# A change to a kernel

A Trainium2 kernel in Tile. Each change is traced through the code before it is run; then its result is given, and at the end why.

## The inputs

From the reference program:

~~~python
D_MODEL = 1024
BATCH = 1
SEQ = 256
DEPTH = 2
D_MIX = D_MODEL
CONV_CH = D_MIX // 2
SGU_CH = D_MIX - CONV_CH
CONV_GROUPS = 8
SGU_HEADS = 4
SGU_HEAD_DIM = SGU_CH // SGU_HEADS
CONV_WIDTH = 31
CHUNK = 128
D_IN = 2 * CONV_CH + 2 * SGU_CH
D_FF = 2816
N_EXPERTS = 8
TOP_K = 2
N_DENSE = (DEPTH + 1) // 2
N_MOE = DEPTH // 2
EPS = 1e-6
kernel_name = "hybrid_conv_gmlp_moe_block"
_drawn_inputs = setup_inputs
def setup_inputs(seed: int = 0) -> dict:
    key = jax.random.key(seed)
    ks = jax.random.split(key, 24)
    nrm = lambda k, shp, s: jax.random.normal(k, shp, jnp.float32) * s
    L = DEPTH
    return {
        "x": nrm(ks[0], (BATCH, SEQ, D_MODEL), 1.0),
        "norm_mix": 1.0 + nrm(ks[1], (L, D_MODEL), 0.05),
        "w_in": nrm(ks[2], (L, D_MODEL, D_IN), D_MODEL ** -0.5),
        "conv_w": nrm(ks[3], (L, CONV_WIDTH, 1, CONV_CH), CONV_WIDTH ** -0.5),
        "conv_b": nrm(ks[4], (L, CONV_CH), 0.02),
        "conv_ng": 1.0 + nrm(ks[5], (L, CONV_CH), 0.05),
        "conv_nb": nrm(ks[6], (L, CONV_CH), 0.02),
        "sgu_ng": 1.0 + nrm(ks[7], (L, SGU_CH), 0.05),
        "sgu_nb": nrm(ks[8], (L, SGU_CH), 0.02),
        "sgu_w": nrm(ks[9], (L, SGU_HEADS, CHUNK, CHUNK), CHUNK ** -0.5),
        "sgu_b": 1.0 + nrm(ks[10], (L, SGU_HEADS, CHUNK), 0.1),
        "w_out": nrm(ks[11], (L, D_MIX, D_MODEL), D_MIX ** -0.5),
        "norm_ffn": 1.0 + nrm(ks[12], (L, D_MODEL), 0.05),
        "ffn_wg": nrm(ks[13], (N_DENSE, D_MODEL, D_FF), D_MODEL ** -0.5),
        "ffn_wu": nrm(ks[14], (N_DENSE, D_MODEL, D_FF), D_MODEL ** -0.5),
        "ffn_wd": nrm(ks[15], (N_DENSE, D_FF, D_MODEL), D_FF ** -0.5),
        "moe_router": nrm(ks[16], (N_MOE, D_MODEL, N_EXPERTS), D_MODEL ** -0.5),
        "moe_wg": nrm(ks[17], (N_MOE, N_EXPERTS, D_MODEL, D_FF), D_MODEL ** -0.5),
        "moe_wu": nrm(ks[18], (N_MOE, N_EXPERTS, D_MODEL, D_FF), D_MODEL ** -0.5),
        "moe_wd": nrm(ks[19], (N_MOE, N_EXPERTS, D_FF, D_MODEL), D_FF ** -0.5),
        "norm_final": 1.0 + nrm(ks[20], (D_MODEL,), 0.05),
    }
def setup_inputs(seed=0):
    import zlib
    import numpy as np
    out = dict(_drawn_inputs(seed))
    spreads = {}
    factors = {'conv_nb': 3.632, 'sgu_nb': 3.929}
    for name, (base, spread) in spreads.items():
        noise = np.random.default_rng([zlib.crc32(name.encode()), seed]).standard_normal(out[name].shape)
        drawn = base * np.exp(spread * noise) if base else spread * noise
        out[name] = __import__('jax').numpy.asarray(drawn.astype(out[name].dtype))
    for name, factor in factors.items():
        out[name] = (out[name] * factor).astype(out[name].dtype)
    return out
~~~

## The kernel

This version passes the check below. Parts that the changes do not touch are left out, as marked.

~~~python
from contextlib import ExitStack
import concourse.bass as bass
import concourse.tile as tile
from concourse import mybir
from concourse._compat import with_exitstack
F32 = mybir.dt.float32
F32R = mybir.dt.float32r
I32 = mybir.dt.int32
AF = mybir.ActivationFunctionType
OP = mybir.AluOpType
AX = mybir.AxisListType
PSUM = bass.MemoryType.PSUM
P = 128
S = 256
NT = 2
D = 1024
KD = D // P
C = 512
NC4 = C // P
W = 31
PAD = W - 1
FF = 2816
KF = FF // P
E = 8
EPS = 1e-6
CHUNKS = [(0, 512), (512, 512), (1024, 512), (1536, 512), (2048, 512), (2560, 256)]
# ... lines 27 to 39 stand in the diff
    tc: tile.TileContext,
    x, norm_mix, w_in, conv_w, conv_b, conv_ng, conv_nb, sgu_ng, sgu_nb, sgu_w, sgu_b,
    w_out, norm_ffn, ffn_wg, ffn_wu, ffn_wd, moe_router, moe_wg, moe_wu, moe_wd, norm_final,
    out,
):
    nc = tc.nc
    V = nc.vector
    A = nc.scalar
    G = nc.gpsimd
    T = nc.tensor
    consts = ctx.enter_context(tc.tile_pool(name="consts", bufs=1))
    rawp = ctx.enter_context(tc.tile_pool(name="raw", bufs=RAW_BUFS))
    splitp = ctx.enter_context(tc.tile_pool(name="split", bufs=SPLIT_BUFS))
    mmp = ctx.enter_context(tc.tile_pool(name="mm", bufs=6, space=PSUM))
    trp = ctx.enter_context(tc.tile_pool(name="tr", bufs=2, space=PSUM))
    xs = consts.tile([P, NT, D], F32, name="xs")
    xv = x[0].rearrange("(t p) d -> p t d", p=P)
    for h in range(2):
        nc.sync.dma_start(xs[:, :, h * 512:(h + 1) * 512], xv[:, :, h * 512:(h + 1) * 512])
    def mm_tile(name):
        return mmp.tile([P, 512], F32, name=name, tag="mm")
    def tr_tile(name="ptr"):
        return trp.tile([P, 512], F32, name=name, tag="tr")
    units = []
    def col_units(w, c0, n, native=()):
        wv = w.rearrange("(k p) f -> p k f", p=P)
        per = 2048 // n
        ids = []
        for k0 in range(0, KD, per):
# ... lines 69 to 72 left out
    def row_units(w, k0, k1, native=False):
        wv = w.rearrange("(k p) f -> p k f", p=P)
        ids = []
# ... lines 76 to 80 left out
    plan = {}
    for l in range(2):
        for hf in range(2):
            plan[l, "gate", hf] = col_units(w_in[l], 512 + hf * 256, 256, NATIVE[l][f"gate{hf}"])
            plan[l, "a", hf] = col_units(w_in[l], hf * 256, 256, NATIVE[l][f"a{hf}"])
        for nm, c0 in (("v", 1536), ("u", 1024)):
# ... lines 87 to 89 left out
        if l == 0:
            for ci, (c0, n) in enumerate(CHUNKS):
                plan["fg", ci] = col_units(ffn_wg[0], c0, n)
                plan["fu", ci] = col_units(ffn_wu[0], c0, n)
            plan["fd"] = row_units(ffn_wd[0], 0, KF)
    for e in range(E):
        for ci, (c0, n) in enumerate(CHUNKS):
# ... lines 97 to 124 stand in the diff
        return ready.pop(i)
    bulk, side = [], []
    pace = dict(left=0.0, hold=0)
    def pop():
        if side and (pace["hold"] <= 0 or not bulk):
            cost, fn, pace["hold"] = side.pop(0)
        else:
            cost, fn = bulk.pop(0)
            pace["hold"] -= 1
        pace["left"] -= cost
        fn()
    def step(us):
        pace["left"] += us
        while (bulk or side) and pace["left"] > 0:
            pop()
        if not (bulk or side):
            pace["left"] = min(pace["left"], 0.0)
    done = set()
    def mark(name):
        return (0.0, lambda: done.add(name), 0)
    def need(name):
        while name not in done:
            pop()
        done.discard(name)
    def spend(us):
        pace["left"] -= us
    def flush():
        while bulk or side:
            pop()
        pace["left"] = 0.0
    def passes(bank, n, w, lo, xs_, c, t, first, last):
        sl = slice(t * P, (t + 1) * P)
        if lo is None:
            T.matmul(bank, xs_[2][:, c, sl], w, start=first, stop=last)
        else:
            T.matmul(bank, xs_[0][:, c, sl], w, start=first, stop=False)
            T.matmul(bank, xs_[0][:, c, sl], lo, start=False, stop=False)
            T.matmul(bank, xs_[1][:, c, sl], w, start=False, stop=last)
    def proj(ids, n, xs_, banks, mid=None):
        k = 0
        for j, i in enumerate(ids):
            hi, lo = unit(i)
            for q in range((2048 if lo is None else 1024) // n):
                for t, b in enumerate(banks):
                    ws = slice(q * n, (q + 1) * n)
                    passes(b[:, :n], n, hi[:, ws], None if lo is None else lo[:, ws], xs_, k, t, k == 0, k == KD - 1)
                k += 1
                step(len(banks) * n * (4 if lo is None else 3) / 2400)
            if mid is not None and j in mid:
                mid[j]()
    def down(ids, k0, as_, banks, first, last, mid=None, tail=0):
        k = k0
        nh = len(ids) - tail
        held = []
# ... lines 179 to 214 left out
    ident = consts.tile([P, P], F32, name="ident")
# ... lines 216 to 218 left out
    trim = consts.tile([P, P], F32, name="trim")
# ... lines 220 to 224 left out
    blk = consts.tile([P, P], F32, name="blk")
# ... lines 226 to 228 left out
    cen = consts.tile([P, P], F32, name="cen")
# ... lines 230 to 240 left out
    vt = consts.tile([P, 64], F32, name="vt")
    cwt = consts.tile([P, 2, W * NC4], F32, name="cwt")
    ps = tr_tile()
# ... lines 244 to 251 left out
    nc.scalar.dma_start(gfin, bass.AP(tensor=norm_final.tensor, offset=norm_final.offset, ap=[[0, P], [1, D]]))
    iot = consts.tile([P, P], F32, name="iot")
    gffn = consts.tile([P, D], F32, name="gffn")
    nc.scalar.dma_start(gffn, bass.AP(tensor=norm_ffn.tensor, offset=norm_ffn.offset + D, ap=[[0, P], [1, D]]))
# ... lines 256 to 266 left out
    smallp = ctx.enter_context(tc.tile_pool(name="small", bufs=2))
    def rsqrt_ops(o, v, n):
# ... lines 269 to 276 left out
        ops = [init, guess]
# ... lines 278 to 286 left out
    xp = tc.alloc_tile_pool(name="xt", bufs=1, side="right")
    class Stage:
        def __init__(self, g0, full, split=True):
            self.g0, self.full, self.split = g0, full, split
        def begin(self):
            self.xh = xp.tile([P, KD, S], F32R, name="xh") if self.split else None
            self.xl = xp.tile([P, KD, S], F32R, name="xl") if self.split else None
# ... lines 294 to 302 stand in the diff
                ps = transpose_pair(xs, k2)
                src += [(2 * k2 + q, ps[:, q * S:(q + 1) * S]) for q in range(2)]
            if self.split:
                for k, ps in src:
                    A.activation(self.xh[:, k], ps, AF.Copy, scale=vt[:, self.g0 + k:self.g0 + k + 1])
                for k, ps in src:
                    V.scalar_tensor_tensor(self.xl[:, k], ps, vt[:, self.g0 + k:self.g0 + k + 1], self.xh[:, k].bitcast(F32),
                                           op0=OP.mult, op1=OP.subtract)
                spend(1.6)
            if self.full:
                for k, ps in src:
                    g = vt[:, self.g0 + k:self.g0 + k + 1]
                    if dve:
                        V.tensor_scalar(self.xf[:, k], ps, g, None, op0=OP.mult)
                    else:
                        A.activation(self.xf[:, k], ps, AF.Copy, scale=g)
        def squares(self, h, pool):
            for t in range(NT):
# ... lines 321 to 327 stand in the diff
        def rstd(self):
            for op in self.rstd_ops():
                op()
        def second(self, pool):
            self.quad(1)
            self.squares(1, pool)
            self.pace_rstd()
        def pace_rstd(self):
            side.extend((0.2, op, 0) for op in self.rstd_ops())
            side.append(mark("r"))
    def transpose_pair(src, k2):
        ps = tr_tile()
        for q in range(2):
            for t in range(NT):
                T.transpose(ps[:, q * S + t * P:q * S + (t + 1) * P], src[:, t, (2 * k2 + q) * P:(2 * k2 + q + 1) * P], ident)
        return ps
    def residual(bk, h):
        for t in range(NT):
            sl = slice(h * 512, (h + 1) * 512)
            V.tensor_tensor(xs[:, t, sl], xs[:, t, sl], bk[t][h], op=OP.add)
    def handover(bk, nxt, pool):
        def right():
            residual(bk, 1)
            nxt.squares(0, pool)
        return dict(left=lambda: residual(bk, 0), half=lambda: nxt.quad(0), right=right)
    def split_ps(h, l, ps):
        A.activation(h, ps, AF.Copy)
        V.tensor_sub(l, ps, h.bitcast(F32))
    def mixer(l, sg, nxt):
# ... lines 357 to 362 stand in the diff
            cpad = pool.tile([P, NC4, PAD + S], F32, name="cpad")
            G.memset(cpad[:, :, :PAD], 0.0)
            sig = pool.tile([P, NT, C], F32, name="sig")
            cg = pool.tile([P, NT, C], F32, name="cg")
            u = pool.tile([P, NT, C], F32, name="u")
            v = pool.tile([P, NT, C], F32, name="v")
# ... lines 369 to 543 stand in the diff
            A.activation(sg[:, :n], pg[:, :n], AF.Silu)
            V.tensor_tensor(sg[:, :n], sg[:, :n], pu[:, :n], op=OP.mult)
        else:
            A.activation(sg[:, :n], pg[:, :n], AF.Silu, scale=g_scale)
            V.scalar_tensor_tensor(sg[:, :n], pu[:, :n], g_scale, sg[:, :n], op0=OP.mult, op1=OP.mult)
        return sg
    def dense(sg, nxt):
        with ExitStack() as c2:
            pool = c2.enter_context(tc.tile_pool(name="ffn", bufs=1))
            xt, r = sg.t, sg.r
            ah = pool.tile([P, KF, S], F32R, name="ah")
            al = pool.tile([P, KF, S], F32R, name="al")
            def transposes(ci, sgs):
                c0, n = CHUNKS[ci]
                for j2 in range(n // 256):
                    ps = tr_tile()
                    for q in range(2):
                        for t in range(NT):
                            o = j2 * 256 + q * P
                            T.transpose(ps[:, q * S + t * P:q * S + (t + 1) * P], sgs[t][:, o:o + P], ident)
                    k = c0 // P + j2 * 2
                    split_ps(ah[:, k:k + 2], al[:, k:k + 2], ps.rearrange("p (c s) -> p c s", c=2))
# ... lines 566 to 574 stand in the diff
                proj(plan["fu", ci], n, xt, pu)
                pend = (ci, [act_unit(pool, n, pg[t], pu[t], r[:, t:t + 1], "sg") for t in range(NT)])
            bk = [[mm_tile("pd") for _ in range(2)] for _ in range(NT)]
            ids = plan["fd"]
            down(ids[:4], 0, (ah, al), bk, True, False)
            transposes(*pend)
            down(ids[4:], 4, (ah, al), bk, False, True, handover(bk, nxt, pool), 4)
    def moe(sg):
        with ExitStack() as c2:
# ... lines 584 to 588 left out
            gate = pool.tile([P, NT, E], F32, name="gate")
# ... lines 590 to 595 left out
            g12 = pool.tile([P, 2, NT], F32, name="g12")
            cmax = pool.tile([P, 1], F32, name="cmax")
            rank = pool.tile([P, NT, E], F32, name="rank")
            sel = pool.tile([P, NT, E], F32, name="sel")
            lg = pool.tile([P, NT, E], F32, name="lg")
# ... lines 601 to 607 stand in the diff
                for t in range(NT):
                    V.tensor_tensor(xg_[:, t, cs], xs[:, t, cs], gffn[:, cs], op=OP.mult)
            sg.rstd()
            pl = tr_tile("plog")
            for t in range(NT):
                for k in range(KD):
# ... lines 614 to 768 left out
            def finish(t):
                ms = smallp.tile([P, 2], F32, name="fms")
                va = smallp.tile([P, 2], F32, name="fva")
                rf = smallp.tile([P, 1], F32, name="frs")
                for h2 in range(2):
                    sl = slice(h2 * 512, (h2 + 1) * 512)
                    sq = pool.tile([P, 512], F32, name="fsq", tag="msg", bufs=4)
# ... lines 776 to 779 left out
                for h2 in range(2):
                    sl = slice(h2 * 512, (h2 + 1) * 512)
                    V.scalar_tensor_tensor(xs[:, t, sl], xs[:, t, sl], rf, gfin[:, sl], op0=OP.mult, op1=OP.mult)
                    nc.sync.dma_start(ov[:, t, sl], xs[:, t, sl])
            for t in range(NT):
                finish(t)
    def manual(on):
        return tc.manual_schedule() if on else ExitStack()
    stages = [Stage(0, True), Stage(16, False), Stage(8, True), Stage(24, True, False)]
    with manual(MANUAL[0]), tc.tile_pool(name="start", bufs=1) as pool:
        stages[0].quad(0)
        unit_next()
        stages[0].quad(1)
        unit_next()
        unit_next()
        for h in range(2):
            stages[0].squares(h, pool)
        stages[0].pace_rstd()
    with manual(MANUAL[1]):
        mixer(0, stages[0], stages[1])
    with manual(MANUAL[2]):
        dense(stages[1], stages[2])
    with manual(MANUAL[3]):
        mixer(1, stages[2], stages[3])
    with manual(MANUAL[4]):
        moe(stages[3])
_INS = ["x", "norm_mix", "w_in", "conv_w", "conv_b", "conv_ng", "conv_nb", "sgu_ng", "sgu_nb", "sgu_w", "sgu_b",
        "w_out", "norm_ffn", "ffn_wg", "ffn_wu", "ffn_wd", "moe_router", "moe_wg", "moe_wu", "moe_wd", "norm_final"]
_OUTS = [((1, S, D), "float32")]
def kernel(**inputs):
# ... lines 810 to 814 left out
    for name in _INS:
        a = _np.ascontiguousarray(inputs[name])
        arrays[f"in_{name}_dram"] = a
        args.append(nc.dram_tensor(f"in_{name}_dram", a.shape, mybir.dt.from_np(a.dtype), kind="ExternalInput").ap())
    for i, (shape, dtype) in enumerate(_OUTS):
        args.append(nc.dram_tensor(f"out_{i}_dram", shape, mybir.dt.from_np(_np.dtype(dtype)), kind="ExternalOutput").ap())
# ... lines 821 to 824 left out
~~~

## The check

Each version is built for the chip and then run in the instruction-level simulator with its race detector on. The run must end, and the outputs must be finite and agree with the reference within bounds. A version can fail by a data race, a semaphore race, a deadlock, NaN or inf, wrong values, a read of memory that it has not written, or a refusal by the build. The simulator fills memory that was never written with NaN and refuses most reads of bytes that still belong to an earlier tile. Tile gives a tile its slot at its first write; tiles of one tag take their slots in the order in which the code first writes them, while other ready work may be reordered; a deadlock over slots is found when the kernel is built. The race detector takes semaphore waits and drains, with what follows from them, as order. Queue order serves between TensorE's matmuls and transposes, except in the row-tile case below; on another engine it does not order a compute instruction's write after an earlier compute instruction's read, whatever the distance. It also counts as data races, when nothing orders them, two engines on one PSUM bank and 32-partition quadrant, reads included; two matmuls from different row tiles of one tiling mode into one bank and quadrant; and two Pool instructions in which different Q7 cores both read or both write the same 16 partitions, the cores being counted from each operand's start partition. A wait on an engine's compute instruction covers its earlier compute instructions. Most reads of SBUF or PSUM bytes last written under another tensor's name are refused, padding included.

## Change 1, to the kernel above

~~~diff
--- before.py
+++ after.py
@@ -27,13 +27,79 @@
 RAW_BUFS = 8
 SPLIT_BUFS = 5
 AHEAD = 3
-MANUAL = (0,0,0,0,0)
+MANUAL = (1, 1, 1, 1, 1)
 NATIVE = (
     dict(gate0=(), a0=(), gate1=(), a1=(), v=(0, 1, 2, 3), u=(0, 1, 2, 3)),
     dict(gate0=(), a0=(), gate1=(), a1=(), v=(0, 1, 2, 3), u=(0, 1, 2, 3)),
 )
 PE_TAPS = (2, 2, 2, 4)
-SGU_LAG = 2.0
+OC_FIRST = True
+class Schedule:
+    DELAY = dict(PE=0.2, DVE=0.13, ACT=0.2, SP=2.0)
+    TABLE = 1.28
+    def __init__(self):
+        self.ops, self.writer, self.readers = [], {}, {}
+    def add(self, eng, cost, fn, r=(), w=(), table=None, delay=None):
+        i = len(self.ops)
+        deps = set()
+        for b in r:
+            if b in self.writer:
+                deps.add(self.writer[b])
+        for b in w:
+            if b in self.writer:
+                deps.add(self.writer[b])
+            deps.update(self.readers.get(b, ()))
+        for b in r:
+            self.readers.setdefault(b, []).append(i)
+        for b in w:
+            self.writer[b] = i
+            self.readers[b] = []
+        deps.discard(i)
+        self.ops.append((eng, cost, fn, sorted(deps), table, self.DELAY[eng] if delay is None else delay))
+    def run(self, table=None):
+        n = len(self.ops)
+        users = [[] for _ in range(n)]
+        left = [len(o[3]) for o in self.ops]
+        for i, o in enumerate(self.ops):
+            for d in o[3]:
+                users[d].append(i)
+        path = [0.0] * n
+        for i in range(n - 1, -1, -1):
+            o = self.ops[i]
+            path[i] = o[1] + max((path[j] + (o[5] if self.ops[j][0] != o[0] or o[0] == "DVE" else 0.0) for j in users[i]), default=0.0)
+        clock = dict(PE=0.0, DVE=0.0, ACT=0.0, SP=0.0)
+        at = [0.0] * n
+        ready = {e: [] for e in clock}
+        for i in range(n):
+            if not left[i]:
+                ready[self.ops[i][0]].append(i)
+        for _ in range(n):
+            best = None
+            for e, q in ready.items():
+                if not q:
+                    continue
+                start = {}
+                for i in q:
+                    load = self.TABLE if e == "ACT" and self.ops[i][4] not in (None, table) else 0.0
+                    start[i] = max(clock[e], at[i]) + load
+                soon = min(start.values()) + 0.05
+                i = max((i for i in q if start[i] <= soon), key=lambda i: (path[i], -i))
+                if best is None or start[i] < best[0]:
+                    best = (start[i], e, i)
+            t0, e, i = best
+            eng, cost, fn, deps, tb, delay = self.ops[i]
+            ready[e].remove(i)
+            if tb is not None and e == "ACT":
+                table = tb
+            clock[e] = t0 + cost
+            fn()
+            for j in users[i]:
+                same = self.ops[j][0] == e and e != "DVE"
+                at[j] = max(at[j], t0 + cost + (0.0 if same else delay))
+                left[j] -= 1
+                if not left[j]:
+                    ready[self.ops[j][0]].append(j)
+        self.total = max(clock.values())
 @with_exitstack
 def hybrid_trunk(
     ctx: ExitStack,
@@ -97,28 +163,39 @@
             plan["mg", e, ci] = col_units(moe_wg[0, e], c0, n)
             plan["mu", e, ci] = col_units(moe_wu[0, e], c0, n)
         plan["md", e] = row_units(moe_wd[0, e], 0, KF)
-    st = dict(next=0, raw=None)
-    ready = {}
+    st = dict(next=0, nraw=0, nsplit=0)
+    ready, rawof = {}, {}
+    def load_raw(i):
+        ap, h, n = units[i]
+        rawof[i] = rawp.tile([P, 2048], F32, name="wraw")
+        if h == 0:
+            rawof[i + 1] = rawof[i]
+        dst = rawof[i].rearrange("p (k f) -> p k f", f=n)
+        m = 2048 // n
+        cut = m // 2 if i == 0 else m
+        for q in range(0, m, cut):
+            nc.sync.dma_start(dst[:, q:q + cut], ap[:, q:q + cut])
+        if h == 2:
+            ready[i] = (rawof[i], None)
+    def split_hi(i):
+        h = units[i][1]
+        ready[i] = [splitp.tile([P, 1024], F32R, name="whi"), None]
+        A.activation(ready[i][0], rawof[i][:, h * 1024:(h + 1) * 1024], AF.Copy)
+    def split_lo(i):
+        h = units[i][1]
+        ready[i][1] = splitp.tile([P, 1024], F32R, name="wlo")
+        V.tensor_sub(ready[i][1], rawof[i][:, h * 1024:(h + 1) * 1024], ready[i][0].bitcast(F32))
     def unit_next():
         i = st["next"]
         st["next"] += 1
-        ap, h, n = units[i]
+        h = units[i][1]
         if h != 1:
-            st["raw"] = rawp.tile([P, 2048], F32, name="wraw")
-            dst = st["raw"].rearrange("p (k f) -> p k f", f=n)
-            m = 2048 // n
-            for q in (range(0, m, m // 2) if i == 0 else (0,)):
-                z = q + m // 2 if i == 0 else m
-                nc.sync.dma_start(dst[:, q:z], ap[:, q:z])
-        if h == 2:
-            ready[i] = (st["raw"], None)
-            return
-        src = st["raw"][:, h * 1024:(h + 1) * 1024]
-        hi = splitp.tile([P, 1024], F32R, name="whi")
-        lo = splitp.tile([P, 1024], F32R, name="wlo")
-        A.activation(hi, src, AF.Copy)
-        V.tensor_sub(lo, src, hi.bitcast(F32))
-        ready[i] = (hi, lo)
+            st["nraw"] += 1
+            load_raw(i)
+        if h != 2:
+            st["nsplit"] += 1
+            split_hi(i)
+            split_lo(i)
     def unit(i):
         while st["next"] <= min(i + AHEAD, len(units) - 1):
             unit_next()
@@ -294,9 +371,10 @@
             self.xf = xp.tile([P, KD, S], F32, name="xf") if self.full else None
             self.ms = smallp.tile([P, NT, 2], F32, name="ms")
             self.r = smallp.tile([P, NT], F32, name="rstd")
+            self.va = smallp.tile([P, 2, NT], F32, name="rms_v")
             self.t = (self.xh, self.xl, self.xf)
-        def quad(self, h, dve=False):
-            if h == 0:
+        def quad(self, h, dve=False, begin=True):
+            if h == 0 and begin:
                 self.begin()
             src = []
             for k2 in (2 * h, 2 * h + 1):
@@ -321,7 +399,7 @@
                 sq = pool.tile([P, 512], F32, name="sq_scr", bufs=1)
                 A.activation(sq, xs[:, t, h * 512:(h + 1) * 512], AF.Square, accum_out=self.ms[:, t, h:h + 1])
         def rstd_ops(self):
-            va = smallp.tile([P, 2, NT], F32, name="rms_v")
+            va = self.va
             return [lambda: V.tensor_scalar(va[:, 0], self.ms[:, :, 0], 1.0 / D, EPS, op0=OP.mult, op1=OP.add),
                     lambda: V.scalar_tensor_tensor(va[:, 1], self.ms[:, :, 1], 1.0 / D, va[:, 0], op0=OP.mult, op1=OP.add),
                     ] + rsqrt_ops(self.r, va[:, 1], NT)
@@ -357,6 +435,9 @@
         with ExitStack() as c2:
             pool = c2.enter_context(tc.tile_pool(name=f"mix{l}", bufs=1))
             xt, r = sg.t, sg.r
+            xh, xl, xf = xt
+            S_ = Schedule()
+            add = S_.add
             sgb = pool.tile([P, 2, C], F32, name="sgb")
             wst = pool.tile([P, 4, P], F32, name="wst")
             swr = pool.tile([P, 4, P], F32, name="swr")
@@ -369,175 +450,276 @@
             acc = pool.tile([P, NC4, S], F32, name="acc")
             xc = pool.tile([P, NC4, S], F32, name="xc")
             y = pool.tile([P, KD, S], F32, name="y")
-            def taps(c):
-                def tap(w):
-                    wv = cwt[:, l, w * NC4 + c:w * NC4 + c + 1]
-                    src = cpad[:, c, w:w + S]
-                    if w == 0:
-                        V.tensor_scalar(acc[:, c], src, wv, vt[:, 32 + 4 * l + c:33 + 4 * l + c], op0=OP.mult, op1=OP.add)
-                    else:
-                        V.scalar_tensor_tensor(acc[:, c], src, wv, acc[:, c], op0=OP.mult, op1=OP.add)
-                return [(0.4, lambda w=w: tap(w)) for w in range(W - PE_TAPS[c])]
-            late = []
-            chains = {}
-            def pe_conv(cs, ps):
-                for c, o in cs:
-                    m = PE_TAPS[c]
-                    for w in range(W - m, W):
-                        dg = pool.tile([P, P], F32, name="dg", bufs=4)
-                        A.activation(dg, cen, AF.Copy, scale=cwt[:, l, w * NC4 + c:w * NC4 + c + 1])
-                        T.matmul(ps[:, o:o + S], dg, cpad[:, c, w:w + S], start=(w == W - m), stop=False)
-                    T.matmul(ps[:, o:o + S], cen, acc[:, c], start=(m == 0), stop=True)
-            def conv_norm(c0, m, silu_late=False):
-                n = 4 * m
-                hold = {}
-                sqc = pool.tile([P, 2, S], F32, name="sqc")
-                va = smallp.tile([P, 8], F32, name="cvar")
-                rs = smallp.tile([P, 8], F32, name="crs")
-                rb = pool.tile([P, 8, 64], F32, name="crb")
-                def centre():
-                    ps = tr_tile("pcen")
-                    pe_conv([(c0 + q, q * S) for q in range(m)], ps)
-                    pv = ps[:, :m * S].rearrange("p (c s) -> p c s", c=m)
-                    A.activation(sqc[:, :m], pv, AF.Square)
-                    A.activation(xc[:, c0:c0 + m], pv, AF.Copy)
-                def variance():
-                    ps = hold["pv"] = tr_tile("pvar")
-                    for q in range(m):
+            sqc = [pool.tile([P, S], F32, name=f"sqc{i}") for i in range(2)]
+            crb = [pool.tile([P, 4, 64], F32, name=f"crb{i}") for i in range(2)]
+            dgs = [pool.tile([P, P], F32, name=f"dg{i}") for i in range(4)]
+            va4 = pool.tile([P, NC4, 4], F32, name="va4")
+            rs4 = pool.tile([P, NC4, 4], F32, name="rs4")
+            st6 = pool.tile([P, 8, 6], F32, name="st6")
+            mv = pool.tile([P, 8, 2], F32, name="mv")
+            va = pool.tile([P, 8], F32, name="vva")
+            rv = pool.tile([P, 8], F32, name="rv")
+            nb = pool.tile([P, 8], F32, name="nb")
+            newt = {}
+            for nm, n in (("r", NT), ("v", 8), (0, 4), (1, 4), (2, 4), (3, 4)):
+                for q, dt in (("t", I32), ("y", F32), ("z", F32)):
+                    newt[nm, q] = pool.tile([P, n], dt, name=f"nw_{nm}_{q}")
+            mm = [mm_tile(f"mm{i}") for i in range(6)]
+            tr = [tr_tile(f"tr{i}") for i in range(2)]
+            count = dict(tr=0, dg=0)
+            def new_tr():
+                i = count["tr"] % 2
+                count["tr"] += 1
+                return tr[i], ("tr", i)
+            held = {}
+            nsp0, nraw0 = st["nsplit"], st["nraw"]
+            back_ = st["next"]
+            ns, nr = st["nsplit"], st["nraw"]
+            for j in range(st["next"] - 1, -1, -1):
+                if j not in ready:
+                    break
+                if units[j][1] != 2:
+                    ns -= 1
+                    held[j] = (("hi", ns % SPLIT_BUFS), ("lo", ns % SPLIT_BUFS))
+            def want(i):
+                while st["next"] <= i:
+                    j = st["next"]
+                    st["next"] += 1
+                    h = units[j][1]
+                    if h != 1:
+                        st["nraw"] += 1
+                        add("SP", 2.91, lambda j=j: load_raw(j), w=(("raw", (st["nraw"] - 1) % RAW_BUFS), "loads"))
+                    rb = ("raw", (st["nraw"] - 1) % RAW_BUFS)
+                    if h == 2:
+                        held[j] = (rb,)
+                        continue
+                    q = st["nsplit"] % SPLIT_BUFS
+                    st["nsplit"] += 1
+                    add("ACT", 0.95, lambda j=j: split_hi(j), r=(rb,), w=(("hi", q), "his"))
+                    add("DVE", 1.14, lambda j=j: split_lo(j), r=(rb, ("hi", q)), w=(("lo", q), "los"))
+                    held[j] = (("hi", q), ("lo", q))
+            def e_proj(ids, n, bk, k_after=None):
+                k = 0
+                for j, i in enumerate(ids):
+                    want(i)
+                    native = units[i][1] == 2
+                    per = (2048 if native else 1024) // n
+                    for q in range(per):
+                        def f(i=i, q=q, k=k, native=native):
+                            hi, lo = ready[i]
+                            ws = slice(q * n, (q + 1) * n)
+                            for t in range(NT):
+                                passes(mm[bk[t]][:, :n], n, hi[:, ws], None if native else lo[:, ws], xt, k, t, k == 0, k == KD - 1)
+                        add("PE", NT * n * (4 if native else 3) / 2400 + 0.02, f,
+                            r=held[i] + ((("xf", k),) if native else (("xh", k), ("xl", k))), w=[("mm", bk[t]) for t in range(NT)])
+                        k += 1
+            def e_transposes(src, names, k2, cost=0.44):
+                ps, nm = new_tr()
+                def f():
+                    for q in range(2):
                         for t in range(NT):
-                            o = q * 4 + t * 2
-                            T.matmul(ps[:, o:o + 2], sqc[:, q, t * P:(t + 1) * P], blk[:, 0:128:64], start=True, stop=True)
-                def spread():
-                    A.activation(rb[:, :n], rs[:, :n, None].to_broadcast([P, n, 64]), AF.Copy)
-                def back_():
-                    ps = hold["pb"] = tr_tile("prb")
-                    for q in range(m):
-                        for t in range(NT):
-                            o = q * 4 + t * 2
-                            T.transpose(ps[:, q * S + t * P:q * S + (t + 1) * P], rb[:, o:o + 2], ident)
-                def scale_():
-                    V.tensor_tensor(xc[:, c0:c0 + m], xc[:, c0:c0 + m],
-                                    hold["pb"][:, :m * S].rearrange("p (c s) -> p c s", c=m), op=OP.mult)
-                    for c in range(c0, c0 + m):
-                        i = 4 * l + c
-                        fn = lambda c=c, i=i: A.activation(y[:, c], xc[:, c], AF.Silu, scale=vt[:, 40 + i:41 + i],
-                                                           bias=vt[:, 48 + i:49 + i])
-                        if silu_late and not chains.get("u"):
-                            late.append(fn)
+                            T.transpose(ps[:, q * S + t * P:q * S + (t + 1) * P],
+                                        src[:, t, (2 * k2 + q) * P:(2 * k2 + q + 1) * P], ident)
+                add("PE", cost, f, r=names, w=(nm,))
+                return ps, nm
+            def e_quad(stg, h):
+                sp, full = stg.split, stg.full
+                for k2 in (2 * h, 2 * h + 1):
+                    ps, nm = e_transposes(xs, [("xs", t, h) for t in range(NT)], k2)
+                    for q in range(2):
+                        k = 2 * k2 + q
+                        src = ps[:, q * S:(q + 1) * S]
+                        g = vt[:, stg.g0 + k:stg.g0 + k + 1]
+                        if sp:
+                            add("ACT", 0.36, lambda k=k, src=src, g=g: A.activation(stg.xh[:, k], src, AF.Copy, scale=g),
+                                r=(nm,), w=(("xh", k),))
+                            add("DVE", 0.40, lambda k=k, src=src, g=g: V.scalar_tensor_tensor(
+                                stg.xl[:, k], src, g, stg.xh[:, k].bitcast(F32), op0=OP.mult, op1=OP.subtract),
+                                r=(nm, ("xh", k)), w=(("xl", k),))
+                        if full:
+                            add("ACT", 0.36, lambda k=k, src=src, g=g: A.activation(stg.xf[:, k], src, AF.Copy, scale=g),
+                                r=(nm,), w=(("xf", k),))
+            def e_squares(stg, h):
+                for t in range(NT):
+                    sq = sqc2[t]
+                    add("ACT", 0.62, lambda t=t, sq=sq: A.activation(
+                        sq, xs[:, t, h * 512:(h + 1) * 512], AF.Square, accum_out=stg.ms[:, t, h:h + 1]),
+                        r=(("xs", t, h),), w=(("sq", t), ("ms", t, h)), delay=0.35)
+            def e_newton(nm, o, vv, n, r_, w_):
+                tt, yy, zz = (newt[nm, q] for q in "tyz")
+                b = (("nw", nm),)
+                add("DVE", 0.075, lambda: V.tensor_scalar(tt, vv.bitcast(I32), 1, None, op0=OP.logical_shift_right), r=r_, w=b)
+                add("DVE", 0.075, lambda: V.tensor_scalar(yy.bitcast(I32), tt, -1.0, float(0x5F3759DF), op0=OP.mult, op1=OP.add), w=b)
+                for i in range(3):
+                    dst = o if i == 2 else yy
+                    add("DVE", 0.075, lambda: V.tensor_tensor(zz, yy, yy, op=OP.mult), w=b)
+                    add("DVE", 0.075, lambda: V.scalar_tensor_tensor(zz, zz, -0.5, vv, op0=OP.mult, op1=OP.mult), w=b)
+                    add("DVE", 0.075, lambda dst=dst: V.scalar_tensor_tensor(dst, zz, 1.5, yy, op0=OP.add, op1=OP.mult),
+                        w=b + (w_ if i == 2 else ()))
+            def e_rstd(stg):
+                va2 = stg.va
+                add("DVE", 0.075, lambda: V.tensor_scalar(va2[:, 0], stg.ms[:, :, 0], 1.0 / D, EPS, op0=OP.mult, op1=OP.add),
+                    r=(("ms", 0, 0), ("ms", 1, 0)), w=("va2",))
+                add("DVE", 0.075, lambda: V.scalar_tensor_tensor(va2[:, 1], stg.ms[:, :, 1], 1.0 / D, va2[:, 0],
+                                                                 op0=OP.mult, op1=OP.add),
+                    r=(("ms", 0, 1), ("ms", 1, 1)), w=("va2",))
+                e_newton("r", stg.r, va2[:, 1], NT, ("va2",), ("rstd",))
+            sqc2 = [pool.tile([P, 512], F32, name=f"sq_{i}") for i in range(2)]
+            if l:
+                e_quad(sg, 1)
+                e_squares(sg, 1)
+                e_rstd(sg)
+            add("ACT", 0.1, lambda: nc.scalar.dma_start(swr, sgu_w[l].rearrange("h t s -> t h s")), w=("swr",), delay=4.0)
+            for i, g in enumerate((sgu_ng, sgu_nb)):
+                add("ACT", 0.1, lambda i=i, g=g: nc.scalar.dma_start(
+                    sgb[:, i], bass.AP(tensor=g.tensor, offset=g.offset + l * C, ap=[[0, P], [1, C]])), w=(("sgb", i),), delay=4.0)
+            for hf in range(2):
+                cs = slice(hf * 256, (hf + 1) * 256)
+                gb, ab = ((0, 1), (2, 3)) if hf == 0 else ((4, 5), (0, 1))
+                e_proj(plan[l, "gate", hf], 256, gb)
+                for t in range(NT):
+                    add("ACT", 0.36, lambda t=t, cs=cs, gb=gb: A.activation(sig[:, t, cs], mm[gb[t]][:, :256], AF.Sigmoid,
+                                                                          scale=r[:, t:t + 1]),
+                        r=(("mm", gb[t]), "rstd"), w=(("sig", hf, t),), table="sigmoid")
+                e_proj(plan[l, "a", hf], 256, ab)
+                for t in range(NT):
+                    add("DVE", 0.33, lambda t=t, cs=cs, ab=ab: V.scalar_tensor_tensor(
+                        cg[:, t, cs], mm[ab[t]][:, :256], r[:, t:t + 1], sig[:, t, cs], op0=OP.mult, op1=OP.mult),
+                        r=(("mm", ab[t]), ("sig", hf, t), "rstd"), w=(("cg", hf, t),))
+                ps, nm = e_transposes(cg, [("cg", hf, t) for t in range(NT)], hf)
+                add("ACT", 0.48, lambda ps=ps, hf=hf: A.activation(
+                    cpad[:, 2 * hf:2 * hf + 2, PAD:], ps.rearrange("p (c s) -> p c s", c=2), AF.Copy),
+                    r=(nm,), w=(("cpad", 2 * hf), ("cpad", 2 * hf + 1)))
+            e_proj(plan[l, "v"], 512, (2, 3))
+            for t in range(NT):
+                add("ACT", 0.57, lambda t=t: A.activation(v[:, t], mm[2 + t], AF.Gelu, scale=r[:, t:t + 1]),
+                    r=(("mm", 2 + t), "rstd"), w=[("v", t, h) for h in range(4)], table="gelu")
+            def e_conv(c):
+                m = PE_TAPS[c]
+                i = 4 * l + c
+                for w in range(W - m):
+                    def f(w=w):
+                        wv = cwt[:, l, w * NC4 + c:w * NC4 + c + 1]
+                        src = cpad[:, c, w:w + S]
+                        if w == 0:
+                            V.tensor_scalar(acc[:, c], src, wv, vt[:, 32 + i:33 + i], op0=OP.mult, op1=OP.add)
                         else:
-                            fn()
-                items = [(0.0, centre, 5), (0.0, variance, 2)]
-                items.append((0.08, lambda: V.tensor_scalar(va[:, :n], hold["pv"][:, :n], EPS, None, op0=OP.add), 1))
-                items += [(0.08, op, 1) for op in rsqrt_ops(rs[:, :n], va[:, :n], n)]
-                items += [(0.0, spread, 3), (0.0, back_, 2), (0.4 * m, scale_, 1)]
-                return items
-            def glu(hf):
-                cs = slice(hf * 256, (hf + 1) * 256)
-                bk = [mm_tile("zg") for _ in range(NT)]
-                mid = {}
-                if hf == 0:
-                    if l:
-                        mid[0] = lambda: sg.second(pool)
-                else:
-                    mid[0] = lambda: to_channels(0)
-                proj(plan[l, "gate", hf], 256, xt, bk, mid)
-                if hf == 0:
-                    need("r")
-                for t in range(NT):
-                    A.activation(sig[:, t, cs], bk[t][:, :256], AF.Sigmoid, scale=r[:, t:t + 1])
-                bk = [mm_tile("za") for _ in range(NT)]
-                proj(plan[l, "a", hf], 256, xt, bk)
-                for t in range(NT):
-                    V.scalar_tensor_tensor(cg[:, t, cs], bk[t][:, :256], r[:, t:t + 1], sig[:, t, cs], op0=OP.mult, op1=OP.mult)
-                spend(1.0)
-            def to_channels(hf):
-                ps = transpose_pair(cg, hf)
-                A.activation(cpad[:, 2 * hf:2 * hf + 2, PAD:], ps.rearrange("p (c s) -> p c s", c=2), AF.Copy)
-                if hf == 0:
-                    a0, a1 = taps(0), taps(1)
-                    m = max(len(a0), len(a1))
-                    for w in range(m):
-                        bulk.extend(a0[w:w + 1] + a1[w:w + 1])
-                    bulk.append((0.0, lambda: side.extend(conv_norm(0, 2, True))))
-                    bulk.extend(taps(2))
-                    bulk.append((0.0, lambda: side.extend(conv_norm(2, 1))))
-                    bulk.extend(taps(3))
-            glu(0)
-            glu(1)
-            def side_loads():
-                nc.scalar.dma_start(swr, sgu_w[l].rearrange("h t s -> t h s"))
-                for i, g in enumerate((sgu_ng, sgu_nb)):
-                    nc.scalar.dma_start(sgb[:, i], bass.AP(tensor=g.tensor, offset=g.offset + l * C, ap=[[0, P], [1, C]]))
-            bk = [mm_tile("zv") for _ in range(NT)]
-            mid = {0: lambda: (to_channels(1), side_loads())}
-            proj(plan[l, "v"], 512, xt, bk, mid)
+                            V.scalar_tensor_tensor(acc[:, c], src, wv, acc[:, c], op0=OP.mult, op1=OP.add)
+                    add("DVE", 0.396, f, r=(("cpad", c),), w=(("acc", c),))
+                b = c % 2 if c < 2 else c
+                pc = mm[b][:, :S]
+                for w in range(W - m, W):
+                    dg = count["dg"] % 4
+                    count["dg"] += 1
+                    add("ACT", 0.3, lambda w=w, dg=dg: A.activation(dgs[dg], cen, AF.Copy, scale=cwt[:, l, w * NC4 + c:w * NC4 + c + 1]),
+                        w=(("dg", dg),))
+                    add("PE", 0.44, lambda w=w, dg=dg: T.matmul(pc, dgs[dg], cpad[:, c, w:w + S], start=(w == W - m), stop=False),
+                        r=(("dg", dg), ("cpad", c)), w=(("mm", b),))
+                add("PE", 0.44, lambda: T.matmul(pc, cen, acc[:, c], start=(m == 0), stop=True), r=(("acc", c),), w=(("mm", b),))
+                sq = sqc[c % 2]
+                add("ACT", 0.27, lambda: A.activation(sq, pc, AF.Square), r=(("mm", b),), w=(("sqc", c % 2),))
+                add("ACT", 0.27, lambda: A.activation(xc[:, c], pc, AF.Copy), r=(("mm", b),), w=(("xc", c),))
+                ps, nm = new_tr()
+                def var():
+                    for t in range(NT):
+                        T.matmul(ps[:, t * 2:t * 2 + 2], sq[:, t * P:(t + 1) * P], blk[:, 0:128:64], start=True, stop=True)
+                add("PE", 0.4, var, r=(("sqc", c % 2),), w=(nm,))
+                add("DVE", 0.075, lambda: V.tensor_scalar(va4[:, c], ps[:, :4], EPS, None, op0=OP.add), r=(nm,), w=(("va4", c),))
+                e_newton(c, rs4[:, c], va4[:, c], 4, (("va4", c),), (("rs4", c),))
+                rb = crb[c % 2]
+                add("ACT", 0.31, lambda: A.activation(rb, rs4[:, c, :, None].to_broadcast([P, 4, 64]), AF.Copy),
+                    r=(("rs4", c),), w=(("crb", c % 2),))
+                ps2, nm2 = new_tr()
+                def tb():
+                    for t in range(NT):
+                        T.transpose(ps2[:, t * P:(t + 1) * P], rb[:, t * 2:t * 2 + 2], ident)
+                add("PE", 0.22, tb, r=(("crb", c % 2),), w=(nm2,))
+                add("DVE", 0.335, lambda: V.tensor_tensor(xc[:, c], xc[:, c], ps2[:, :S], op=OP.mult), r=(nm2,), w=(("xc", c),))
+                add("ACT", 0.4, lambda: A.activation(y[:, c], xc[:, c], AF.Silu, scale=vt[:, 40 + i:41 + i], bias=vt[:, 48 + i:49 + i]),
+                    r=(("xc", c),), w=(("y", c),), table="silu")
+            e_conv(0)
+            e_conv(1)
+            e_proj(plan[l, "u"], 512, (4, 5))
             for t in range(NT):
-                A.activation(v[:, t], bk[t], AF.Gelu, scale=r[:, t:t + 1])
-            st6 = smallp.tile([P, 8, 6], F32, name="st6")
-            mv = smallp.tile([P, 8, 2], F32, name="mv")
-            va = smallp.tile([P, 8], F32, name="vva")
-            rv = smallp.tile([P, 8], F32, name="rv")
-            nb = smallp.tile([P, 8], F32, name="nb")
-            def stats(i):
-                t, h = divmod(i, 4)
-                V.bn_stats(st6[:, i], v[:, t, h * P:(h + 1) * P])
-            def centre_v():
-                V.scalar_tensor_tensor(nb, mv[:, :, 0], -1.0, rv, op0=OP.mult, op1=OP.mult)
-                for i in range(8):
-                    t, h = divmod(i, 4)
-                    A.activation(v[:, t, h * P:(h + 1) * P], v[:, t, h * P:(h + 1) * P], AF.Identity,
-                                 scale=rv[:, i:i + 1], bias=nb[:, i:i + 1])
-            items = [(0.2, lambda i=i: stats(i), 0) for i in range(8)]
-            items += [(0.08, lambda i=i: V.bn_aggr(mv[:, i], st6[:, i]), 0) for i in range(8)]
-            items.append((0.08, lambda: V.tensor_scalar(va, mv[:, :, 1], EPS, None, op0=OP.add), 1))
-            items += [(0.08, op, 1) for op in rsqrt_ops(rv, va, 8)]
-            items.append((0.08, centre_v, 6))
-            for i in range(2):
-                items.append((1.14, lambda i=i: V.tensor_tensor(v, v, sgb[:, i, None, :].to_broadcast([P, NT, C]),
-                                                                op=(OP.mult, OP.add)[i]), 1))
-            side.extend([(0.0, lambda: None, 4)] + items + [mark("v")])
-            def mask_w():
-                ps = tr_tile()
+                add("ACT", 0.57, lambda t=t: A.activation(u[:, t], mm[4 + t], AF.Gelu, scale=r[:, t:t + 1]),
+                    r=(("mm", 4 + t), "rstd"), w=[("u", t, h) for h in range(4)], table="gelu")
+            ps, nm = new_tr()
+            def tw(ps=ps):
                 for h in range(4):
                     T.transpose(ps[:, h * P:(h + 1) * P], swr[:, h], ident)
-                V.tensor_tensor(wst, ps.rearrange("p (h t) -> p h t", h=4),
-                                trim[:, None, :].to_broadcast([P, 4, P]), op=OP.mult)
-                spend(0.7)
-            bk = [mm_tile("zu") for _ in range(NT)]
-            proj(plan[l, "u"], 512, xt, bk, {0: mask_w})
+            add("PE", 0.44, tw, r=("swr",), w=(nm,))
+            add("DVE", 0.6, lambda ps=ps: V.tensor_tensor(wst, ps.rearrange("p (h t) -> p h t", h=4),
+                                                          trim[:, None, :].to_broadcast([P, 4, P]), op=OP.mult), r=(nm,), w=("wst",))
+            for i in range(8):
+                t, h = divmod(i, 4)
+                add("DVE", 0.2, lambda i=i, t=t, h=h: V.bn_stats(st6[:, i], v[:, t, h * P:(h + 1) * P]), r=(("v", t, h),), w=(("st6", i),))
+                add("DVE", 0.075, lambda i=i: V.bn_aggr(mv[:, i], st6[:, i]), r=(("st6", i),), w=(("mv", i),))
+            add("DVE", 0.075, lambda: V.tensor_scalar(va, mv[:, :, 1], EPS, None, op0=OP.add),
+                r=[("mv", i) for i in range(8)], w=("vva",))
+            e_newton("v", rv, va, 8, ("vva",), ("rv",))
+            add("DVE", 0.075, lambda: V.scalar_tensor_tensor(nb, mv[:, :, 0], -1.0, rv, op0=OP.mult, op1=OP.mult), r=("rv",), w=("nb",))
+            for i in range(8):
+                t, h = divmod(i, 4)
+                add("ACT", 0.39, lambda i=i, t=t, h=h: A.activation(
+                    v[:, t, h * P:(h + 1) * P], v[:, t, h * P:(h + 1) * P], AF.Identity, scale=rv[:, i:i + 1], bias=nb[:, i:i + 1]),
+                    r=("nb", "rv"), w=(("v", t, h),))
             for t in range(NT):
-                A.activation(u[:, t], bk[t], AF.Gelu, scale=r[:, t:t + 1])
-            need("v")
-            sps = []
+                for i in range(2):
+                    add("DVE", 0.6, lambda i=i, t=t: V.tensor_tensor(v[:, t], v[:, t], sgb[:, i], op=(OP.mult, OP.add)[i]),
+                        r=(("sgb", i),), w=[("v", t, h) for h in range(4)])
             for t in range(NT):
-                sp = mm_tile("sp")
-                sps.append(sp)
+                sp = mm[2 + t]
+                def fs(t=t, sp=sp):
+                    for h in range(4):
+                        T.matmul(sp[:, h * P:(h + 1) * P], wst[:, h], v[:, t, h * P:(h + 1) * P], start=True, stop=True)
+                add("PE", 0.88, fs, r=["wst"] + [("v", t, h) for h in range(4)], w=(("mm", 2 + t),))
                 for h in range(4):
-                    T.matmul(sp[:, h * P:(h + 1) * P], wst[:, h], v[:, t, h * P:(h + 1) * P], start=True, stop=True)
-            def gating(t, h):
-                sl = slice(h * P, (h + 1) * P)
-                V.scalar_tensor_tensor(u[:, t, sl], sps[t][:, sl], vt[:, 56 + 4 * l + h:57 + 4 * l + h], u[:, t, sl],
-                                       op0=OP.add, op1=OP.mult)
-            side[0:0] = [(0.27, lambda t=t, h=h: gating(t, h), 0) for t in range(NT) for h in range(4)] + [mark("u")]
-            pace["hold"] = 3
-            chains["u"] = True
-            while late:
-                late.pop(0)()
-            step(SGU_LAG)
-            need("u")
+                    sl = slice(h * P, (h + 1) * P)
+                    add("DVE", 0.265, lambda t=t, h=h, sl=sl, sp=sp: V.scalar_tensor_tensor(
+                        u[:, t, sl], sp[:, sl], vt[:, 56 + 4 * l + h:57 + 4 * l + h], u[:, t, sl], op0=OP.add, op1=OP.mult),
+                        r=(("mm", 2 + t),), w=(("u", t, h),))
             for c2_ in range(2):
-                ps = transpose_pair(u, c2_)
-                A.activation(y[:, 4 + c2_ * 2:6 + c2_ * 2], ps.rearrange("p (c s) -> p c s", c=2), AF.Copy)
-            bk = [[mm_tile("wo") for _ in range(2)] for _ in range(NT)]
-            down(plan[l, "og"], 4, (None, None, y), bk, True, False)
-            oc = plan[l, "oc"]
-            flush()
-            ch = conv_norm(3, 1)
-            ch[0][1]()
-            down(oc[:1], 0, (None, None, y), bk, False, False)
-            for it in ch[1:]:
-                it[1]()
-            down(oc[1:], 2, (None, None, y), bk, False, True, handover(bk, nxt, pool), 1)
+                ps, nm = e_transposes(u, [("u", t, h) for t in range(NT) for h in (2 * c2_, 2 * c2_ + 1)], c2_)
+                add("ACT", 0.48, lambda ps=ps, c2_=c2_: A.activation(
+                    y[:, 4 + c2_ * 2:6 + c2_ * 2], ps.rearrange("p (c s) -> p c s", c=2), AF.Copy),
+                    r=(nm,), w=(("y", 4 + 2 * c2_), ("y", 5 + 2 * c2_)))
+            ob = ((0, 1), (4, 5))
+            started = set()
+            def e_out(i, k0, last):
+                want(i)
+                parts = [(q, t, hs) for q in range(2) for t in range(NT) for hs in ((0, 1),)]
+                if last:
+                    parts = [(q, t, (h,)) for h in range(2) for q in range(2) for t in range(NT)]
+                for q, t, hs in parts:
+                    first = [h for h in hs if (t, h) not in started]
+                    started.update((t, h) for h in first)
+                    k = k0 + q
+                    def f(i=i, q=q, t=t, hs=hs, first=bool(first), k=k):
+                        w = ready[i][0]
+                        for h in hs:
+                            o = q * D + h * 512
+                            T.matmul(mm[ob[t][h]], y[:, k, t * P:(t + 1) * P], w[:, o:o + 512], start=first, stop=last and q == 1)
+                    add("PE", 0.86 * len(hs), f, r=held[i] + (("y", k),), w=[("mm", ob[t][h]) for h in hs])
+            og, oc = plan[l, "og"], plan[l, "oc"]
+            order = [(oc[0], 0), (og[0], 4), (og[1], 6), (oc[1], 2)] if OC_FIRST else [(og[0], 4), (og[1], 6), (oc[0], 0), (oc[1], 2)]
+            for i in sorted(i for i, _ in order):
+                want(i)
+            e_conv(2)
+            e_conv(3)
+            for j, (i, k0) in enumerate(order):
+                e_out(i, k0, j == 3)
+            nxt.begin()
+            for h in range(2):
+                for t in range(NT):
+                    sl = slice(h * 512, (h + 1) * 512)
+                    add("DVE", 0.6, lambda t=t, h=h, sl=sl: V.tensor_tensor(xs[:, t, sl], xs[:, t, sl], mm[ob[t][h]], op=OP.add),
+                        r=(("mm", ob[t][h]),), w=(("xs", t, h),))
+                e_quad(nxt, h) if h == 0 or nxt.split else None
+                e_squares(nxt, h)
+            want(st["next"] + AHEAD - 1)
+            if nxt.split:
+                e_rstd(nxt)
+            S_.run()
     def act_unit(pool, n, pg, pu, g_scale, name):
         sg = pool.tile([P, 512], F32, name=name, tag="msg", bufs=4)
         if g_scale is None:
@@ -566,9 +748,7 @@
             pend = None
             for ci, (c0, n) in enumerate(CHUNKS):
                 pg = [mm_tile("pg") for _ in range(NT)]
-                proj(plan["fg", ci], n, xt, pg, {0: lambda: sg.second(pool)} if ci == 0 else None)
-                if ci == 0:
-                    need("r")
+                proj(plan["fg", ci], n, xt, pg)
                 if pend is not None:
                     transposes(*pend)
                 pu = [mm_tile("pu") for _ in range(NT)]
@@ -601,7 +781,6 @@
             pool = tc.alloc_tile_pool(name="route", bufs=1)
             ht, r = sg.xf, sg.r
             sg.quad(1, True)
-            sg.squares(1, pool)
             xg_ = pool.tile([P, NT, D], F32, name="xg_")
             for hf in range(2):
                 cs = slice(hf * 512, (hf + 1) * 512)
~~~

### Trace

1. The hunks, in order.
 - Constants: `MANUAL` becomes all ones, `SGU_LAG` goes, `OC_FIRST` and class `Schedule` arrive (host-side ordering of closures).
 - Weights: `unit_next` is split into `load_raw`, `split_hi`, `split_lo` (tags `wraw`, 8 slots; `whi` and `wlo`, 5 each).
 - `Stage`: `va` moves into `begin`, and `quad` gains `begin=`.
 - `mixer` is rewritten: six fixed `mm` tiles, two fixed `tr` tiles, new scratch, every operation passed through `add`, then `S_.run()`.
 - `dense`: `sg.second(pool)` and `need("r")` are removed.
 - `moe`: `sg.squares(1, pool)` is removed.

2. Weight slots. `load_raw(i)` allocates and writes in one closure, with `w=(("raw", slot), "loads")`, so loads keep their order; "his" and "los" do the same for the splits. Does a new tenant enter before the old tenant's readers are registered? In `e_proj`, `want(i)` comes just before the reads of unit i, and the split unit five earlier has had its reads added by then. For the output weights, `for i in sorted(...)` wants all four at once. With `per = 2048 // n`, v and u have two raw tiles each, after four gate/a raw tiles, and og and oc have two each if native. The slot reused by og[0] is eight loads back, which is the first gate tile, already read. The splits that read it are issued before `S_.run()`, in mixer 0's case by `unit_next` in the start block, so this reuse is covered.

3. PSUM. Six `mm` tiles plus two `tr` tiles of [128,512] F32 are 2 KiB each per partition, which is eight banks in all. The Trainium skill's PSUM page gives 8 banks of 2 KiB. Can two groups collide in one bank? Gate 0 uses mm 0 and 1, a0 uses 2 and 3, gate 1 uses 4 and 5, a1 uses 0 and 1 again. The second use of mm 0 lists `w=("mm", 0)`, so it follows the Sigmoid readers of the first. Convolutions 0 and 1 also take mm 0 and 1, after the `cg` reads. `sp` takes mm 2 and 3 after the v Gelu. Convolutions 2 and 3 take mm 2 and 3 after the gating reads. The output banks (0,1) and (4,5) follow the readers of convolutions 0 and 1 and of u. Each use is an entire dependency on a named bank, so no open group is interleaved with another there.

4. Output accumulation. `started` sets `first` by host order: oc[0], og[0], og[1], oc[1]. For (t,h) = (0,0) the first part has start true at k = 0. The middle ones are false, and `last` is oc[1] with q == 1. Each part writes the same `("mm", ...)`, which forces this order through the writer chain. One bank holds one group, so start clears no other group's bits.

5. Stage handover out of mixer 0. `nxt.begin()` makes new xh and xl in a pool of one buffer. The first write of new xh needs `("xs", t, 0)`, which needs the residual adds, hence every output part, hence every projection that reads the old xh and xl. The old readers all come before it. `e_quad` runs for h = 0 and 1, `e_squares` for both, then `e_rstd(nxt)`, so stage 1's `r` is written before `dense` reads `r[:, t:t + 1]`. The removed `sg.second` and `need("r")` in `dense` are covered by this.

6. Stage handover into mixer 1. `dense` still runs `nxt.quad(0)` and `nxt.squares(0, pool)` through `handover`. In mixer 1 the `if l:` block adds `e_quad(sg, 1)`, `e_squares(sg, 1)`, `e_rstd(sg)`. Every later use of `r` lists "rstd" in its reads, and the final Newton operation writes "rstd". This one closes.

7. Stage 3 in `moe`. It has `split` False, so `e_quad(nxt, 0)` fills only xf for k 0..3, and `moe` runs `sg.quad(1, True)` for the rest. `e_squares(nxt, h)` runs for h 0 and 1, so removing `sg.squares(1, pool)` loses nothing, and `sg.rstd()` is still called directly.

8. Stage 0, whose code is outside the diff. The start block does `quad(0)`, `quad(1)`, both `squares`, then `stages[0].pace_rstd()`. That function is `side.extend((0.2, op, 0) for op in self.rstd_ops())` plus `side.append(mark("r"))`. It issues no instruction; it only queues closures. Who runs them? Queue entries are run only by `pop`, and the printed callers of `pop` are `step`, `need` and `flush`. In the old mixer, `proj` called `step` and then `need("r")` forced the remainder before the first Sigmoid.

9. Does the new mixer drain `side`? Its body holds no `step`, no `need` and no `flush`. `e_proj` calls `passes` directly, not `proj`, and `e_out` replaces `down`. `S_.run()` calls only functions in `S_.ops`. `load_raw`, `split_hi` and `split_lo` do not touch `side`. Does `e_rstd` run for l = 0? The call for `sg` sits under `if l:`, so it is skipped; the only one left is `e_rstd(nxt)`, which concerns stage 1. In `Schedule.add`, `if b in self.writer` finds no "rstd" writer while the l = 0 projections are added, so the Sigmoid carries no edge to one.

10. Following the bytes in mixer 0: `r = sg.r` is the stage 0 tile `self.r = smallp.tile([P, NT], F32, name="rstd")`, allocated in `begin`. No instruction traced before this point writes it; `squares` writes `ms` and its scratch `sq`, not `r`. The first consumer is `A.activation(sig[:, t, cs], mm[gb[t]][:, :256], AF.Sigmoid, scale=r[:, t:t + 1])`, at hf = 0, t = 0, a [128,1] pointer operand. The Trainium skill's ScalarE page describes such a scale as a per-partition operand read by the instruction, so those bytes are needed. The cg product and the v and u Gelu read `r` too. The queued closures first run when `dense` reaches `proj` and its `step`, after the whole of mixer 0 has been issued. Program order therefore puts the read before the tile's first write, and since a slot is given at first write, the tile has no written bytes when it is read.

11. The manual flag cannot repair this: a dependency tracker following program order treats the later write as coming after the read. The fault does not depend on timing.

12. Weighing. The slot, bank, accumulation and stage 1–3 handovers close on printed lines. Stage 0's reciprocal RMS is only queued, and the drain that ran it went with the old mixer. The read is certain on every schedule and occurs at the first Sigmoid, ahead of any output in which NaN could show. The expected failure is a refusal of a read of never-written memory, with NaN as the less likely form if the read were allowed to proceed.

Verdict before the run: it reads memory that it has not written, or goes out of bounds (chance of passing: 4 in 100).

### Result

The version read memory that it had not written, or went out of bounds.

~~~text
RuntimeError: Attempt to read data for sbuf tensor rstd_140 (id: 26) accessed memory that's potentially conflicting with
  - rows_92 (line 309, id: 12)
~~~

## Trying a fix

Steps 8 to 10 found this fault. The refused tensor, rstd_140 (id 26), is stage 0's `self.r`; its unwritten bytes still count as those of rows_92 (id 12), to which line 309 belongs. The start block has to issue the statistics operations itself, since mixer 0 drains no queue.

~~~diff
--- before.py
+++ after.py
@@ -974,5 +974,5 @@
         for h in range(2):
             stages[0].squares(h, pool)
-        stages[0].pace_rstd()
+        stages[0].rstd()
     with manual(MANUAL[1]):
         mixer(0, stages[0], stages[1])
~~~

`rstd()` runs the same closures right after both `squares`, so `r` is written before the first Sigmoid, and Tile tracks that dependency across the blocks. No tile is added and `side` stays empty. The other stages already compute their `r` directly or in `S_`. The remaining risk is a second fault that the early refusal hid: the rewritten mixer, its slot reuse or its manual order have not run to the end yet. Chance of passing: 85 in 100.

The patched version passed the check.

The run confirms the cause, and the whole check passed, though not on a chip. The patch cures the fault: the same operations now write `r` before mixer 0 reads it. It gives up one freedom: stage 0's statistics are issued in the start block, outside `S_`, which cannot interleave them with its own work. A `flush()` there, or `e_rstd(sg)` for both layers in place of `pace_rstd()`, are other places to mend.

## Why change 1 failed

The deciding rule comes from the stated check and the message: most reads of bytes still under another tile's name are refused, and this one was. Before the change, `proj`, through `step`, and then `need("r")` in the old mixer ran the queued closures ahead of the first Sigmoid. The message does not name the reader; that Sigmoid is likely.

A chip would give wrong values (not run): by the code, leftover bytes would scale the gate, cg, v and u.

The trace in hindsight. Steps 8 to 10 decided it, and they hold.
Step 1 is too wide in "every operation passed through `add`": `G.memset(cpad[:, :, :PAD], 0.0)` is still issued directly, before `S_.run()`, so `Schedule` does not place it.
Step 2's count, two raw tiles each for v and u after four for gate and a, holds: 1024 x 512 weights take 8 x 512 = 4096 columns per partition, two [P, 2048] tiles; gate and a, 256 wide, take 8 x 256 = 2048 columns, one tile each, four in all.
Its "if native" for og and oc rested on left-out lines.
Step 5 is too wide in "hence every output part": the adds for h = 0 wait only for the parts that write `mm[ob[t][0]]`, so the h = 1 parts of `oc[1]` may come later; all the projections still come first.
Step 12's NaN alternative did not occur, and its "never-written memory" was memory that still counted as another tile's. The failing run did not settle the bank and slot closings, but the patched version passed with those lines unchanged.

To carry over. When a kernel's queued closures are replaced by another scheduler, check for each queue still being filled that some remaining call drains it before the first reader of what it writes.
